# A change to a kernel

A Trainium2 kernel in raw Bass. Each change is traced through the code before it is run; then its result is given, and at the end why.

## The inputs

From the reference program:

~~~python
D_MODEL = 1024
BATCH = 1
SEQ = 128
DEPTH = 1
DEC_BATCH = 1
DEC_SEQ = 1024
PAST_LEN = 256
GRID_W = 64
W_A = 256
W_B = 256
W_C = 512
HEAD_C = 64
H_C = W_C // HEAD_C
D_MIX = W_A + W_B + W_C
CONV_A = 3
CONV_B = 31
LORA_W = 64
LORA_A = 64
N_DIR = 2
OFF_B = 4 * W_A
OFF_C = OFF_B + 3 * W_B
SHIFT_W = 3 * W_C + N_DIR * LORA_W + N_DIR * LORA_A
OFF_G = OFF_C + SHIFT_W
D_IN = OFF_G + W_C
RMS_EPS = 1e-6
LN_EPS = 1e-5
GN_EPS = 64e-5
kernel_name = "hybrid_conv_rwkv7_flow_step"
_drawn_inputs = setup_inputs
def setup_inputs(seed: int = 0) -> dict:
    key = jax.random.key(seed)
    ks = jax.random.split(key, 32)
    nrm = lambda i, shape, s: jax.random.normal(ks[i], shape, jnp.float32) * s
    L = DEPTH
    return {
        'x_prompt': nrm(0, (BATCH, SEQ, D_MODEL), 1.0),
        'x_sample': nrm(1, (DEC_BATCH, DEC_SEQ, D_MODEL), 1.0),
        'c': nrm(2, (DEC_BATCH, D_MODEL), 1.0),
        'state_rwkv': nrm(3, (DEC_BATCH, DEPTH, N_DIR, H_C, HEAD_C, HEAD_C), 0.3),
        'c_ctx': nrm(4, (D_MODEL,), 1.0),
        'ada_w': nrm(5, (L, D_MODEL, 3 * D_MODEL), 0.5 * D_MODEL ** -0.5),
        'ada_b': nrm(6, (L, 3 * D_MODEL), 0.02),
        'g_pre': 1.0 + nrm(7, (L, D_MODEL), 0.05),
        'g_post': 1.0 + nrm(8, (L, D_MODEL), 0.05),
        'w_in': nrm(9, (L, D_MODEL, D_IN), D_MODEL ** -0.5),
        'conv_a': nrm(10, (L, CONV_A, W_A), CONV_A ** -0.5),
        'conv_b': nrm(11, (L, CONV_B, W_B), CONV_B ** -0.5),
        'conv_b_bias': nrm(12, (L, W_B), 0.02),
        'ln_b_g': 1.0 + nrm(13, (L, W_B), 0.05),
        'ln_b_b': nrm(14, (L, W_B), 0.02),
        'mu': jax.random.uniform(ks[15], (L, SHIFT_W), jnp.float32, 0.1, 0.9),
        'w0': jax.random.uniform(ks[16], (L, N_DIR, W_C), jnp.float32, -4.0, 1.0),
        'w2': nrm(17, (L, N_DIR, LORA_W, W_C), 0.1 * LORA_W ** -0.5),
        'a0': nrm(18, (L, N_DIR, W_C), 0.5),
        'a2': nrm(19, (L, N_DIR, LORA_A, W_C), 0.1 * LORA_A ** -0.5),
        'k_k': 0.85 + nrm(20, (L, W_C), 0.05),
        'k_a': 1.0 + nrm(21, (L, W_C), 0.05),
        'r_k': nrm(22, (L, H_C, HEAD_C), 0.1),
        'gn_g': 1.0 + nrm(23, (L, W_C), 0.05),
        'gn_b': nrm(24, (L, W_C), 0.02),
        'w_out': nrm(25, (L, D_MIX, D_MODEL), D_MIX ** -0.5),
    }
def setup_inputs(seed=0):
    import zlib
    import numpy as np
    out = dict(_drawn_inputs(seed))
    spreads = {}
    factors = {'state_rwkv': 7.734,
     'g_post': 3.986,
     'conv_b_bias': 8.0,
     'ln_b_g': 8.0,
     'ln_b_b': 49.869,
     'w2': 4.072,
     'gn_g': 5.306,
     'gn_b': 24.182}
    for name, (base, spread) in spreads.items():
        noise = np.random.default_rng([zlib.crc32(name.encode()), seed]).standard_normal(out[name].shape)
        drawn = base * np.exp(spread * noise) if base else spread * noise
        out[name] = __import__('jax').numpy.asarray(drawn.astype(out[name].dtype))
    for name, factor in factors.items():
        out[name] = (out[name] * factor).astype(out[name].dtype)
    return out
~~~

## The kernel

This version passes the check below. Parts that the changes do not touch are left out, as marked.

~~~python
from contextlib import ExitStack
import concourse.bass as bass
from concourse import mybir
ALU = mybir.AluOpType
ACT = mybir.ActivationFunctionType
F32 = mybir.dt.float32
F32R = mybir.dt.float32r
P = 128
D_MODEL = 1024
KT = D_MODEL // P
SEQ, DEC_SEQ = 128, 1024
GRID_W = 64
ROWS = DEC_SEQ // GRID_W
TP, TS = 2, 132
W = TS + DEC_SEQ + 2
NB = 3
NC = W // NB
# ... lines 18 to 24 left out
RMS_EPS, LN_EPS, GN_EPS, KK_EPS = 1e-6, 1e-5, 64e-5, 1e-12
VEC_ROWS = {}
# ... lines 27 to 30 left out
    VEC_ROWS[_name] = (_n, _rows)
# ... lines 32 to 35 left out
PIECES = [("gc", 14), ("gc", 15), ("u2", 5), ("u1", 4), ("gb", 6), ("xa", 0), ("cg", 2), ("bg", 1), ("ga", 3),
# ... lines 37 to 40 left out
RING = 3
PIECE = 2048
N_ADA = KT
GATE_AFTER = 1
GATES = KT // 2
LOADS = [("ada", k) for k in range(KT)]
for _n in range(len(PIECES)):
# ... lines 48 to 58 stand in the diff
    ctx = ExitStack()
    with ctx:
        def sb(name, *shape):
# ... lines 62 to 73 left out
        ps = ctx.enter_context(nc.psum_tensor("ps", [P, 8, 512], F32))
        gate_dram = nc.dram_tensor("gate_scratch", [2, D_MODEL], F32, kind="Internal").ap()
# ... lines 76 to 80 left out
        zc = sb("zc", 18, W)
        zc_at = place(zc)
        vT, kT, rT, kkT = (zc[:, 4 * n:4 * n + 4, :] for n in range(4))
        lwT, laT = zc[:, 16, :], zc[:, 17, :]
        zflat = zc[:, :, :].rearrange("p a w -> p (a w)")
        xtok = zflat[:, 0:9 * D_MODEL].rearrange("p (i d) -> p i d", i=9)
# ... lines 87 to 95 left out
        shf = sb("shf", KT, 2)
        scl = sb("scl", KT, 2)
# ... lines 98 to 100 left out
        eye = sb("eye", P)
# ... lines 102 to 108 left out
        def carve(start=0):
            at = [start]
# ... lines 111 to 123 left out
        def cols(name):
            return vec[:, VEC_ROWS[name][0]:VEC_ROWS[name][0] + VEC_ROWS[name][1]]
# ... lines 126 to 130 left out
        ring = take(RING, PIECE)
        take(2, PIECE)
        lo2 = take(4, W)
# ... lines 134 to 138 left out
        w_rest = rounded("weights_rest", arena_at, RING, PIECE)
        w_round = rounded("weights_rounded", arena_at + 4 * RING * PIECE, 2, PIECE)
        lo2_r = rounded("input_rest_2", arena_at + 4 * (RING + 2) * PIECE, 4, W)
        kk_r = rounded("input_rest_1", zc_at + 4 * 12 * W, 4, W)
        hi_of_h = rounded("input_rounded", hT_at, KT, W)
        lo_full = [kkT[:, k, :] if k < 4 else lo2[:, k - 4, :] for k in range(KT)]
        lo_of_h = [kk_r[:, k, :] if k < 4 else lo2_r[:, k - 4, :] for k in range(KT)]
        T = zc[:, 0:8, :]
        xa, ya = rT, zc[:, 16:18, :]
# ... lines 148 to 155 stand in the diff
        part1 = ExitStack()
        def sem1(name):
            s = part1.enter_context(nc.semaphore(name))
            sems1.append(s.num)
            return s
# ... lines 161 to 167 stand in the diff
        s_wh = sem1("weights_rounded")
        s_wo1 = sem1("weights_rest_ready")
        s_hf = sem1("hT_copied_full")
        s_hs = [sem1("hT_rest_by_pool"), sem1("hT_rest_by_dve")]
        s_gu = sem1("gate_weights_used")
        s_gr = sem1("gate_row_ready")
        s_gst = sem1("gate_row_stored")
        s_const = sem1("constants_built")
# ... lines 176 to 181 stand in the diff
        s_tm = sem1("tanh_of_modulation")
# ... lines 183 to 195 stand in the diff
        s_gb = sem1("gate_b_ready")
        s_xa = sem1("xa_copied")
        s_cx = sem1("cg_times_xa_ready")
# ... lines 199 to 217 left out
        s_kp = sem1("kk_deviation_spread")
        s_kn = sem1("kk_normalised")
        s_gc = sem1("gate_c_ready")
# ... lines 221 to 226 stand in the diff
            return ps[:, NB * (j % 2):NB * (j % 2) + NB, 0:NC]
        def as3(a):
            return a.rearrange("p (n w) -> p n w", n=NB)
        def read_by(j):
            i = j - TILES.index(TILES[j])
            if TILES[j] == "u2":
                i += TILES.count("gc")
            return {"u2": s_th, "u1": s_glu, "gb": s_gb, "xa": s_xa, "cg": s_cx, "bg": s_bg, "ga": s_ya,
                    "mix": s_raw, "gc": s_gc}[TILES[j]], i + 1
        with nc.Block() as block:
            @block.sync
            def _(sp):
                def flat(a):
                    names = "abcd"[:len(a.shape)]
                    return a if len(names) == 1 else a.rearrange(f"{' '.join(names)} -> ({' '.join(names)})")
                def load_ada(k):
                    sp.dma_start(ring[:, k % RING, :], ada_w[0, k * P:(k + 1) * P, 0:2048]).then_inc(s_wl[k % RING], 16)
# ... lines 244 to 255 stand in the diff
                    sp.dma_start(mix_dram[first:first + 2].rearrange("m p w -> p m w"), tiles).then_inc(spilled, 16)
                for n, (kind, k) in enumerate(LOADS):
                    if n >= RING:
                        before, m = LOADS[n - RING]
                        used, per = {"ada": (s_wu, 1), "gate": (s_gu, 1), "z": (s_z, 2)}[before]
                        sp.wait_ge(used, per * (m + 1))
                    slot = ring[:, n % RING, :]
                    if kind == "ada":
                        if k >= RING:
                            load_ada(k)
                    elif kind == "gate":
                        sp.dma_start(slot.rearrange("p (k n) -> p k n", k=2),
                                     ada_w[0, 2 * k * P:2 * (k + 1) * P, 2048:3072].rearrange("(k p) n -> p k n", p=P)).then_inc(s_wl[n % RING], 16)
                    else:
                        at = 256 * PIECES[k][1]
# ... lines 271 to 283 stand in the diff
                        spill(6, T[:, 6:8, :], s_gc, 4, s_sg)
                    if (kind, k) == ("z", MIX0 // 2 + RING):
# ... lines 286 to 292 stand in the diff
            @block.gpsimd
            def _(pool):
                n_pool = [0]
                def link(ins):
# ... lines 297 to 302 stand in the diff
                    m = blocks[:, l, :].rearrange("p (n b) -> p n b", b=b)
                    link(pool.affine_select(out=m, in_=m, compare_op=ALU.is_ge, fill=0.0, base=0,
                                            pattern=[[-b, P // b], [0, b]], channel_multiplier=1))
                    link(pool.affine_select(out=m, in_=m, compare_op=ALU.is_ge, fill=0.0, base=b - 1,
                                            pattern=[[b, P // b], [0, b]], channel_multiplier=-1))
                    if l == 0:
                        pool.tensor_copy(eye[:, :], blocks[:, 0, :]).then_inc(s_const, 1)
# ... lines 310 to 319 left out
                for d in range(2):
                    for half in range(2):
                        r = slice(64 * half, 64 * half + 64)
                        for slot, kind in enumerate((0, 1, 0)):
                            link(pool.tensor_copy(tri[r, d, slot, :], triw[r, 2 * d + kind, r]))
                for n, e in enumerate((RMS_EPS, LN_EPS, KK_EPS, GN_EPS)):
                    pool.memset(epst[:, n:n + 1], e)
                link(pool.memset(back, 0.0))
# ... lines 328 to 353 stand in the diff
                            pool.wait_ge(s_mix, m)
                        pool.wait_ge(s_raw, m + 1)
# ... lines 356 to 391 stand in the diff
                    if a:
                        act.wait_ge(s_ks, NB * a)
                    act.activation(zc[:, 17, :], kT[:, a, :], ACT.Square, scale=col("k_k", a)).then_inc(s_kq, 1)
                    r = slice(32 * a, 32 * a + 32)
                    for n in range(NB):
                        act.wait_ge(s_ks, NB * a + n + 1)
                        act.activation(kn[r, n * NC:(n + 1) * NC], ps[r, 6 + n % 2, 0:NC], ACT.Sqrt,
                                       bias=epst[r, 2:3]).then_inc(s_kd, 1)
                def layer_norm():
                    for n in range(NB):
                        cut = slice(n * NC, (n + 1) * NC)
                        act.wait_ge(s_lx, n + 1)
                        act.activation(T[:, 2:4, cut], T[:, 0:2, cut], ACT.Square).then_inc(s_lq, 1)
                        act.wait_ge(s_lv, n + 1)
                        act.activation(raw[:, 0, cut], ps[:, 7, 0:NC], ACT.Sqrt, bias=epst[:, 1:2]).then_inc(s_ls, 1)
                    for g in range(2):
                        act.wait_ge(s_lr, g + 1)
                        act.activation(T[:, 2 + g, :], T[:, g, :], ACT.Tanh, scale=0.5).then_inc(s_lt, 1)
                round_weights(1)
                for j, kind in enumerate(TILES):
# ... lines 412 to 415 left out
                    if kind == "u2":
                        act.activation(as3(T[:, h, :]), z, ACT.Tanh, scale=0.5).then_inc(s_th, 1)
                    elif kind == "gb":
                        if h == 0:
                            act.wait_ge(s_sg, 32)
                        act.activation(as3(T[:, 6 + h, :]), z, ACT.Tanh, scale=0.5).then_inc(s_th, 1)
                    elif kind == "xa":
                        act.activation(as3(xa[:, h, :]), z, ACT.Copy).then_inc(s_xa, 1)
                    elif kind == "ga":
                        act.activation(as3(xa[:, 2 + h, :]), z, ACT.Tanh, scale=0.5).then_inc(s_th, 1)
                    elif kind == "mix":
# ... lines 427 to 435 left out
                        act.activation(as3(raw[:, i % 2, :]), z, ACT.Copy).then_inc(s_raw, 1)
                    elif kind == "gc":
                        act.activation(as3(T[:, 4 + i, :]), z, ACT.Tanh, scale=0.5).then_inc(s_th, 1)
# ... lines 439 to 448 left out
            def _(pe):
                pe.wait_ge(s_const, 1)
                pe.wait_ge(s_c, 32)
# ... lines 452 to 479 stand in the diff
                        cut = slice(n * NC, (n + 1) * NC)
                        if n == 0:
# ... lines 482 to 484 left out
                        pe.matmul(ps[:, 6, 0:NC], ones[:, :], T[:, 4, cut], start=True, stop=False)
                        pe.matmul(ps[:, 6, 0:NC], ones[:, :], T[:, 5, cut], start=False, stop=True).then_inc(s_lm, 1)
                    if step > 0:
# ... lines 488 to 493 left out
                        pe.matmul(ps[:, 7, 0:NC], ones[:, :], T[:, 3, cut], start=False, stop=True).then_inc(s_lv, 1)
                def kk_norm(a):
                    pe.wait_ge(s_kq, a + 1)
                    for n in range(NB):
                        if n == 2:
                            pe.wait_ge(s_kd, NB * a + 1)
                        elif a:
                            pe.wait_ge(s_kd, NB * a)
                        pe.matmul(ps[32 * a:32 * a + 32, 6 + n % 2, 0:NC], heads[:, 48:80], zc[:, 17, n * NC:(n + 1) * NC],
                                  start=True, stop=True).then_inc(s_ks, 1)
                pe.wait_ge(s_const, 2)
                pe.wait_ge(s_w2, 32)
                for j in range(len(TILES)):
                    p = j // 2
                    cut = slice(P * (j % 2), P * (j % 2) + P)
# ... lines 509 to 525 stand in the diff
                        if b == NB - 1:
                            last.then_inc(s_z, 1)
                        if j == MIX0 or (j == MIX0 + 1 and b == 0):
                            layer_norm(NB * (j - MIX0) + b)
                        if MIX0 + 6 <= j <= MIX0 + 9 and b == 0:
                            kk_norm(j - MIX0 - 6)
                    g = p - GATE_AFTER
# ... lines 533 to 542 stand in the diff
                for a in range(PAIRS):
                    for n in range(NB):
                        at = NB * a + n
                        if at >= 2:
                            pe.wait_ge(s_kn, at - 1)
                        pe.matmul(ps[:, 6 + at % 2, 0:NC], back[:, a, :], kn[:, n * NC:(n + 1) * NC],
                                  start=True, stop=True).then_inc(s_kp, 1)
            @block.vector
            def _(dve):
                n_dve = [0]
                def link(ins):
                    n_dve[0] += 1
                    ins.then_inc(s_dve, 1)
                    dve.wait_ge(s_dve, n_dve[0])
                dve.wait_ge(s_ct, 1)
                dve.tensor_copy(vec[:, 0:N_C], ps[:, 5, 0:N_C]).then_inc(s_vc, 1)
                dve.wait_ge(s_vc, 1)
                dve.wait_ge(s_tm, 1)
# ... lines 561 to 572 stand in the diff
                dve.tensor_scalar(cb[:, :], ps[:, 7, 0:N_CB], 0.5, None, ALU.mult)
                dve.wait_ge(s_vc, 2)
                dve.tensor_scalar(cah[:, :], cols("conv_a"), 0.5, None, ALU.mult)
                dve.tensor_scalar(hmu[:, :], cols("mu"), 0.5, None, ALU.mult)
                dve.tensor_scalar(hka[:, :], cols("k_a"), 0.5, None, ALU.mult)
                dve.tensor_scalar(oka[:, :], cols("k_a"), -0.5, 1.0, ALU.mult, ALU.add)
# ... lines 579 to 600 stand in the diff
                assert sum(taps_after.values()) == 2 * CONV_B
                taps_done = [0]
                def conv_some(n):
                    for _ in range(n):
# ... lines 605 to 610 left out
                def conv_taps(g, first, last):
                    x, o = T[:, 2 + g, :], T[:, 4 + g, :]
                    order = [CONV_B // 2] + [t for t in range(CONV_B) if t != CONV_B // 2]
                    for t in order[first:last]:
# ... lines 615 to 619 left out
                        for at, n, step in ((TP, SEQ, 1), (TS, ROWS, GRID_W)):
                            lo, hi = max(0, -off), min(n, n - off)
# ... lines 622 to 624 left out
                            done = dve.scalar_tensor_tensor(out=o[:, a:b], in0=x[:, a + off * step:b + off * step], scalar=w,
# ... lines 626 to 630 left out
                def conv_a_half(g):
# ... lines 632 to 634 left out
                    for t, off in ((0, -1), (2, 1)):
# ... lines 636 to 638 left out
                        lo, hi = max(0, -off), GRID_W - max(0, off)
                        link(dve.scalar_tensor_tensor(out=og[:, :, lo:hi], in0=xg[:, :, lo + off:hi + off], scalar=w,
                                                      in1=og[:, :, lo:hi], op0=ALU.mult, op1=ALU.add))
                def layer_norm():
                    for n in range(NB):
                        cut = slice(n * NC, (n + 1) * NC)
                        dve.wait_ge(s_lm, n + 1)
                        dve.tensor_tensor(T[:, 0:2, cut], T[:, 4:6, cut],
                                          ps[:, 6, 0:NC].unsqueeze(1).to_broadcast([P, 2, NC]), ALU.subtract).then_inc(s_lx, 1)
# ... lines 648 to 651 left out
                    for g in range(2):
                        dve.tensor_scalar(T[:, g, :], T[:, g, :], col("ln_b_g", g), col("ln_b_b", g),
                                          ALU.mult, ALU.add).then_inc(s_lr, 1)
# ... lines 655 to 660 left out
                def kk_ready():
                    for at in range(NB * PAIRS):
                        a, cut = at // NB, slice(at % NB * NC, at % NB * NC + NC)
                        dve.wait_ge(s_kp, at + 1)
                        dve.scalar_tensor_tensor(out=kkT[:, a, cut], in0=kT[:, a, cut], scalar=col("k_k", a),
                                                 in1=ps[:, 6 + at % 2, 0:NC], op0=ALU.mult, op1=ALU.mult).then_inc(s_kn, 1)
                for j, kind in enumerate(TILES):
                    h, z = j % 2, zbanks(j)
# ... lines 669 to 675 stand in the diff
                    if kind == "u1":
                        dve.wait_ge(s_th, 5 + h)
                        dve.scalar_tensor_tensor(out=as3(T[:, 2 + h, :]), in0=as3(T[:, h, :]), scalar=1.0, in1=z,
                                                 op0=ALU.add, op1=ALU.mult).then_inc(s_glu, 1)
                    elif kind == "gb":
                        dve.wait_ge(s_th, 7 + h)
                        dve.scalar_tensor_tensor(out=as3(T[:, 6 + h, :]), in0=as3(T[:, 6 + h, :]), scalar=1.0, in1=z,
                                                 op0=ALU.add, op1=ALU.mult).then_inc(s_gb, 1)
                    elif kind == "cg":
# ... lines 685 to 691 stand in the diff
                    elif kind == "ga":
                        dve.wait_ge(s_th, 9 + h)
                        link(dve.scalar_tensor_tensor(out=as3(xa[:, 2 + h, :]), in0=as3(xa[:, 2 + h, :]), scalar=1.0, in1=z,
                                                      op0=ALU.add, op1=ALU.mult))
                        dve.wait_ge(s_bg, h + 1)
                        dve.tensor_tensor(ya[:, h, :], ya[:, h, :], xa[:, 2 + h, :], ALU.mult).then_inc(s_ya, 1)
                    elif kind == "mix":
# ... lines 699 to 702 left out
                        dve.scalar_tensor_tensor(out=o, in0=nsum[:, 1:W - 1], scalar=hmu[:, i:i + 1], in1=o,
                                                 op0=ALU.mult, op1=ALU.add).then_inc(s_mix, 1)
                        if i == 11:
                            dve.wait_ge(s_kd, NB * PAIRS)
                            dve.reciprocal(kn, kn).then_inc(s_kr, 1)
                    elif kind == "gc":
                        dve.wait_ge(s_th, i + 1)
                        dve.scalar_tensor_tensor(out=as3(T[:, 4 + i, :]), in0=as3(T[:, 4 + i, :]), scalar=1.0, in1=z,
                                                 op0=ALU.add, op1=ALU.mult).then_inc(s_gc, 1)
# ... lines 712 to 777 left out
        lo, hi = slice(0, 64), slice(64, 128)
# ... lines 779 to 809 left out
        def flat(t):
            return t.rearrange("p d a c -> p (d a) c")
# ... lines 812 to 816 left out
        with nc.Block() as block:
            @block.sync
            def _(sp):
                for d in DIRS:
                    for g, r in enumerate(HALVES):
                        sp.dma_start(sio[r, d], state_in[d, g]).then_inc(q_sl, 16)
                sp.wait_ge(q_fc, 1)
                for d in DIRS:
                    for g, r in enumerate(HALVES):
                        sp.dma_start(state_out[d, g], sio[r, d]).then_inc(q_ns, 16)
                sp.wait_ge(q_ns, 64)
            @block.tensor
            def _(pe):
# ... lines 830 to 993 left out
            def _(act):
                def stage_lora(n):
                    earlier(act, q_lora, 2 * n)
                    for which, src in enumerate((lwT, laT)):
                        for d, r in enumerate(HALVES):
                            act.activation(ls[r, which, r], src[r, STARTS[n][d]:STARTS[n][d] + C], ACT.Copy).then_inc(q_stage, 1)
                def decay_tanh(n):
                    act.wait_ge(q_xw, n + 1)
                    act.activation(xw, xw, ACT.Tanh, scale=0.5).then_inc(q_tw, 1)
                    act.wait_ge(q_tw, n + 1)
                    act.activation(xw, xw, ACT.Copy, bias=1.0).then_inc(q_p1, 1)
                def rate_tanh(n):
                    act.wait_ge(q_xa, n + 1)
                    act.activation(av, av, ACT.Tanh, scale=0.5).then_inc(q_ta, 1)
                def key_factor(n):
# ... lines 1009 to 1011 left out
                    for a in range(PAIRS):
                        act.activation(kd[:, :, a, :], av[:, :, a, :], ACT.Identity, bias=oka[:, a:a + 1],
                                       scale=hka[:, a:a + 1]).then_inc(q_f, 1)
# ... lines 1015 to 1089 left out
            def _(pool):
# ... lines 1091 to 1135 left out
            def _(dve):
# ... lines 1137 to 1165 left out
                def over_decay(n, slot):
                    src, ready, count, done = ((av, q_b, 2 * (n + 1), q_bN), (kd, q_kd, 2 * (n + 1), q_kN))[slot]
# ... lines 1168 to 1190 left out
                def transpose_x(n, l):
                    dve.wait_ge(q_Q, 5 * n + l)
                    dve.transpose(flat(X), flat(bank(1))).then_inc(q_X, 1)
# ... lines 1194 to 1269 left out
        XO = 3
# ... lines 1271 to 1282 left out
        WO_ORDER = (2, 3, 0, 1)
        REST_OF_WO_BY = (0, 1, 1, 1)
# ... lines 1285 to 1331 left out
        with nc.Block() as block:
            @block.sync
            def _(sp):
# ... lines 1335 to 1341 left out
                for c in range(WO_PARTS):
                    at = 2 * P * WO_ORDER[c]
# ... lines 1344 to 1361 left out
            def _(pe):
# ... lines 1363 to 1400 left out
                def output(i):
                    pe.wait_ge(f_yl, needs[i])
                    at = first_col[i]
                    if i >= 2:
                        pe.wait_ge(s_og, i - 1)
                    for n in range(8):
                        k = 2 * WO_ORDER[n // 2] + n % 2
                        if i == 0 and n % 2 == 0:
                            by = REST_OF_WO_BY[n // 2]
# ... lines 1410 to 1412 left out
                        hi, rest = (yab_hi, yab_lo) if k < 4 else (y_hi, y_lo)
                        hi, rest = (v[:, k % 4, at:at + P] for v in (hi, rest))
# ... lines 1415 to 1433 left out
            def _(act):
# ... lines 1435 to 1437 left out
                def deviation(b):
                    act.wait_ge(f_pv, 4 * b + 4)
                    if b:
                        act.wait_ge(f_pr, 4 * b)
                    n = width(CUTS[b])
                    act.activation(sd[:, 0:n], ps[:, 6, 0:n], ACT.Sqrt, bias=epst[:, 3:4], scale=1.0 / HEAD).then_inc(f_sd, 1)
# ... lines 1444 to 1447 left out
                def mean_square(i):
# ... lines 1449 to 1452 left out
                    act.activation(gout[:, i % 2, :], ps[:, b:b + 2, :].rearrange("p b n -> p (b n)"), ACT.Square,
                                   accum_out=ss2[:, i:i + 1]).then_inc(s_oq, 1)
# ... lines 1455 to 1499 left out
            def _(pool):
# ... lines 1501 to 1514 left out
            def _(dve):
# ... lines 1516 to 1536 left out
                def finish(i):
                    b, slot = 2 * (i % 2), i % XO
# ... lines 1539 to 1595 left out
~~~

## The check

Each version is built for the chip and then run in the instruction-level simulator with its race detector on. The run must end, and the outputs must be finite and agree with the reference within bounds. A version can fail by a data race, a semaphore race, a deadlock, NaN or inf, wrong values, a read of memory that it has not written, or a refusal by the build. The simulator fills memory that was never written with NaN and refuses most reads of bytes that still belong to an earlier tile. The race detector takes semaphore waits and drains, with what follows from them, as order. Queue order serves between TensorE's matmuls and transposes, except in the row-tile case below; on another engine it does not order a compute instruction's write after an earlier compute instruction's read, whatever the distance. It also counts as data races, when nothing orders them, two engines on one PSUM bank and 32-partition quadrant, reads included; two matmuls from different row tiles of one tiling mode into one bank and quadrant; and two Pool instructions in which different Q7 cores both read or both write the same 16 partitions, the cores being counted from each operand's start partition. A wait on an engine's compute instruction covers its earlier compute instructions. Most reads of SBUF or PSUM bytes last written under another tensor's name are refused, padding included.

## Change 1, to the kernel above

~~~diff
--- before.py
+++ after.py
@@ -48,11 +48,14 @@
     LOADS.append(("z", _n))
     if 0 <= _n - GATE_AFTER < GATES:
         LOADS.append(("gate", _n - GATE_AFTER))
-HT_BANKS = [(k, TP, P, 0, 0) for k in range(KT)] + \
-           [(k, TS + 512 * g, 512, 1 + 4 * g, 1) for g in range(2) for k in range(KT)]
-REST_BY = [1 if n % 5 in (1, 3) else 0 for n in range(len(HT_BANKS))]
+GROUPS = ((0,), (1, 2), (3, 4), (5, 6), (7, 8))
+H_CUTS = [(n, k) for n in range(NB) for k in range(KT)]
+EVICT_BY = [1, 1, 1, 1, 1, 0, 0, 0, 0]
+REST_BY = [[0, 1, 0, 1, 0, 1, 0, 1], [0, 1, 0, 1, 0, 1, 0, 1], [0, 1, 0, 1, 0, 1, 0, 1]]
 def rests(by, n):
-    return REST_BY[:n].count(by)
+    return sum(row.count(by) for row in REST_BY[:n])
+def evicted(by, i):
+    return 2 * EVICT_BY[:i + 1].count(by)
 def hybrid_step_kernel(nc, x_prompt, x_sample, c, state_rwkv, c_ctx, ada_w, ada_b, g_pre, g_post, w_in,
                        conv_a, conv_b, conv_b_bias, ln_b_g, ln_b_b, mu, w0, w2, a0, a2, k_k, k_a,
                        r_k, gn_g, gn_b, w_out, y_prompt, y_sample, new_state):
@@ -148,8 +151,8 @@
         va, vb = raw[:, 0, 0:P], raw[:, 0, P:2 * P]
         junk = kn[:, 16:16 + D_MODEL]
         spare = rT.rearrange("p a w -> p (a w)")
-        row, adab = spare[0:2, 0:2048], spare[0:2, 2048:4096]
-        grow, gpost = zc[0:2, 16, 0:D_MODEL], zc[0:2, 17, 0:D_MODEL]
+        row, adab = spare[:, 0:512], spare[:, 512:1024]
+        grow, gpost = zc[:, 16, 0:256], zc[:, 17, 0:256]
         blocks = raw[:, 1, 0:7 * P].rearrange("p (l j) -> p l j", l=7)
         triw = nsum[:, 0:4 * P].rearrange("p (l j) -> p l j", l=4)
         ss, rs = small[:, 0:9], small[:, 9:18]
@@ -161,7 +164,7 @@
         sems1 = []
         s_vec = sem1("vectors_landed")
         s_w2 = sem1("lora_landed")
-        s_x = [sem1(f"x_landed_{i}") for i in range(3)]
+        s_x = [sem1(f"x_landed_{g}") for g in range(len(GROUPS))]
         s_adab = sem1("ada_b_landed")
         s_wl = [sem1(f"weights_landed_{i}") for i in range(RING)]
         s_wu = sem1("weights_used")
@@ -176,6 +179,8 @@
         s_pool = sem1("pool_chain")
         s_dve = sem1("dve_chain")
         s_c = sem1("modulation_landed")
+        s_clear = sem1("row_buffers_cleared")
+        s_pclear = sem1("row_banks_cleared")
         s_ct = sem1("modulation_transposed")
         s_vt = sem1("vectors_transposed")
         s_vc = sem1("vectors_copied")
@@ -183,13 +188,15 @@
         s_smod = sem1("silu_of_modulation")
         s_row = sem1("ada_rows_copied")
         s_at = sem1("ada_transposed")
-        s_sc = sem1("scale_shift_ready")
         s_ss = sem1("squares_summed")
         s_ms = sem1("mean_square_ready")
         s_sd = sem1("x_deviation_ready")
         s_xn = sem1("x_normalised")
         s_xt = sem1("x_transposed")
-        s_ha = sem1("hT_written_by_act")
+        s_xc = [sem1("xT_copied_by_act"), sem1("xT_copied_by_dve")]
+        s_w0 = sem1("first_half_of_first_weights_rounded")
+        s_r0 = sem1("first_half_of_first_weights_rest_ready")
+        s_ha = sem1("hT_rounded")
         s_z = sem1("tile_projected")
         s_th = sem1("tanh_ready")
         s_glu = sem1("glu_ready")
@@ -221,6 +228,13 @@
         s_sa = sem1("ya_spilled")
         s_sb = sem1("yb_spilled")
         s_sg = sem1("gate_c_spilled")
+        def xT_half(i, half):
+            at = TP if i == 0 else TS + P * (i - 1)
+            return (kkT, lo2)[half][:, 0:4, at:at + P]
+        def xbank(i, half):
+            return ps[:, 1 + 2 * (i % 2) + half, :]
+        def inside(n):
+            return max(TP, NC * n), min(W - 2, NC * (n + 1))
         def dest(m):
             return zc[:, m + 8 if m < 4 else m if m < 8 else m - 8 if m < 12 else m + 4, :]
         def zbanks(j):
@@ -244,12 +258,18 @@
                 given = {"c_ctx": c_ctx, "c": c, "g_pre": g_pre, "conv_b_bias": conv_b_bias, "ln_b_g": ln_b_g,
                          "ln_b_b": ln_b_b, "mu": mu, "w0": w0, "a0": a0, "k_k": k_k, "k_a": k_a, "r_k": r_k,
                          "gn_g": gn_g, "gn_b": gn_b, "conv_a": conv_a}
+                xs = x_sample[0].rearrange("(i p) d -> p i d", p=P)
+                for name in ("c_ctx", "c"):
+                    r0, n = VEC_ROWS[name]
+                    sp.dma_start(va[r0:r0 + n, :], flat(given[name]).rearrange("(r p) -> r p", p=P)).then_inc(s_c, 16)
+                sp.dma_start(xtok[:, 0, :], x_prompt[0]).then_inc(s_x[0], 16)
+                for g, tiles in enumerate(GROUPS[1:]):
+                    sp.dma_start(xtok[:, tiles[0]:tiles[-1] + 1, :], xs[:, tiles[0] - 1:tiles[-1], :]).then_inc(s_x[g + 1], 16)
+                for k in range(RING):
+                    load_ada(k)
                 for name, (r0, n) in VEC_ROWS.items():
-                    sp.dma_start(va[r0:r0 + n, :], flat(given[name]).rearrange("(r p) -> r p", p=P)).then_inc(
-                        s_c if name in ("c_ctx", "c") else s_vec, 16)
-                    if name == "c":
-                        for k in range(RING):
-                            load_ada(k)
+                    if name not in ("c_ctx", "c"):
+                        sp.dma_start(va[r0:r0 + n, :], flat(given[name]).rearrange("(r p) -> r p", p=P)).then_inc(s_vec, 16)
                 sp.dma_start(vb[0:N_CB, :], conv_b.rearrange("a j (h p) -> (a j h) p", p=P)).then_inc(s_vec, 16)
                 def spill(first, tiles, ready, count, spilled):
                     sp.wait_ge(ready, count)
@@ -271,13 +291,15 @@
                         sp.dma_start(slot.rearrange("p (k n) -> p k n", k=KT),
                                      w_in[0, :, at:at + 256].rearrange("(k p) n -> p k n", p=P)).then_inc(s_wl[n % RING], 16)
                     if n == 0:
+                        sp.wait_ge(s_clear, 1)
                         for s in range(2):
-                            sp.dma_start(adab[s:s + 1, :], ada_b[:, 0:2048]).then_inc(s_adab, 16)
-                            sp.dma_start(grow[s:s + 1, :], ada_b[:, 2048:3072]).then_inc(s_adab, 16)
-                            sp.dma_start(gpost[s:s + 1, :], g_post).then_inc(s_adab, 16)
+                            sp.dma_start(adab[s:P:32, :], ada_b[:, 0:2048].rearrange("o (b n) -> (o b) n", n=512)).then_inc(s_adab, 16)
+                            sp.dma_start(grow[s:P:32, :], ada_b[:, 2048:3072].rearrange("o (b n) -> (o b) n", n=256)).then_inc(s_adab, 16)
+                            sp.dma_start(gpost[s:P:32, :], g_post.rearrange("o (b n) -> (o b) n", n=256)).then_inc(s_adab, 16)
                     if (kind, k) == ("z", GATE_AFTER + GATES + 2):
                         sp.wait_ge(s_gr, 1)
-                        sp.dma_start(gate_dram, grow).then_inc(s_gst, 16)
+                        for s in range(2):
+                            sp.dma_start(gate_dram[s:s + 1, :].rearrange("o (b n) -> (o b) n", n=256), grow[s:P:32, :]).then_inc(s_gst, 16)
                     if (kind, k) == ("z", 4):
                         spill(4, T[:, 4:6, :], s_gc, 2, s_sg)
                     if (kind, k) == ("z", 5):
@@ -286,7 +308,7 @@
                         spill(0, ya, s_ya, 2, s_sa)
                     if (kind, k) == ("z", MIX0 // 2 + RING + 1):
                         spill(2, T[:, 6:8, :], s_yb, 2, s_sb)
-                sp.wait_ge(s_gst, 16)
+                sp.wait_ge(s_gst, 32)
                 sp.wait_ge(s_sg, 32)
                 sp.wait_ge(s_sa, 16)
                 sp.wait_ge(s_sb, 16)
@@ -297,6 +319,9 @@
                     n_pool[0] += 1
                     ins.then_inc(s_pool, 1)
                     pool.wait_ge(s_pool, n_pool[0])
+                pool.memset(adab, 0.0)
+                pool.memset(grow, 0.0)
+                pool.memset(gpost, 0.0).then_inc(s_clear, 1)
                 link(pool.memset(blocks, 1.0))
                 for l in range(7):
                     b = 1 << l
@@ -328,26 +353,31 @@
                 link(pool.affine_select(out=back, in_=back, compare_op=ALU.not_equal, fill=1.0, base=0,
                                         pattern=[[-32, 4], [-16, 2], [0, HEAD]], channel_multiplier=1))
                 link(pool.memset(kn[:, 0:16], 0.0))
-                for a in (0, TS - 2, W - 2):
+                for v in (kkT, lo2):
+                    pool.memset(v[:, 0:4, TS - 2:TS], 0.0)
+                for a in (0, W - 2):
                     for v, n in ((hi_of_h, KT), (kk_r, 4), (lo2_r, 4)):
                         last = pool.tensor_copy(v[:, :, a:a + 2], kn[:, 0:2 * n].rearrange("p (k c) -> p k c", c=2))
                 last.then_inc(s_const, 1)
-                def split_rest(p):
-                    slot = ring[:, LOADS.index(("z", p)) % RING, :]
-                    pool.wait_ge(s_wh, p + 1)
-                    pool.tensor_tensor(w_rest[:, LOADS.index(("z", p)) % RING, :], slot,
-                                       w_round[:, p % 2, :].bitcast(F32), ALU.subtract).then_inc(s_wo1, 1)
-                for n, (k, at, w, _, s) in enumerate(HT_BANKS):
-                    if n == KT + 2:
-                        split_rest(0)
-                    if REST_BY[n] != 0:
+                def split_rest(p, cut):
+                    slot = ring[:, LOADS.index(("z", p)) % RING, cut]
+                    return pool.tensor_tensor(w_rest[:, LOADS.index(("z", p)) % RING, cut], slot,
+                                              w_round[:, p % 2, cut].bitcast(F32), ALU.subtract)
+                pool.wait_ge(s_w0, 1)
+                split_rest(0, slice(0, PIECE // 2)).then_inc(s_r0, 1)
+                pool.wait_ge(s_wh, 1)
+                split_rest(0, slice(PIECE // 2, PIECE)).then_inc(s_wo1, 1)
+                for at, (n, k) in enumerate(H_CUTS):
+                    if REST_BY[n][k] != 0:
                         continue
-                    pool.wait_ge(s_hf, n + 1)
-                    pool.tensor_tensor(lo_of_h[k][:, at:at + w], lo_full[k][:, at:at + w], hi_of_h[:, k, at:at + w].bitcast(F32),
+                    lo, hi = inside(n)
+                    pool.wait_ge(s_ha, at + 1)
+                    pool.tensor_tensor(lo_of_h[k][:, lo:hi], lo_full[k][:, lo:hi], hi_of_h[:, k, lo:hi].bitcast(F32),
                                        ALU.subtract).then_inc(s_hs[0], 1)
                 for j in range(len(TILES)):
                     if j % 2 == 0 and j // 2 + 1 < len(PIECES):
-                        split_rest(j // 2 + 1)
+                        pool.wait_ge(s_wh, j // 2 + 2)
+                        split_rest(j // 2 + 1, slice(0, PIECE)).then_inc(s_wo1, 1)
                     m = j - MIX0
                     if m >= 0:
                         if m:
@@ -356,36 +386,47 @@
                         pool.tensor_tensor(nsum[:, 1:W - 1], raw[:, m % 2, 0:W - 2], raw[:, m % 2, 2:W], ALU.add).then_inc(s_sum, 1)
             @block.scalar
             def _(act):
-                xs = x_sample[0].rearrange("(i p) d -> p i d", p=P)
-                act.dma_start(xtok[:, 0, :], x_prompt[0]).then_inc(s_x[0], 16)
-                act.dma_start(xtok[:, 1:5, :], xs[:, 0:4, :]).then_inc(s_x[1], 16)
-                act.dma_start(xtok[:, 5:9, :], xs[:, 4:8, :]).then_inc(s_x[2], 16)
                 act.dma_start(w2s[:, :], w2.rearrange("a n r d -> (a n r) d")).then_inc(s_w2, 16)
                 act.dma_start(a2s[:, :], a2.rearrange("a n r d -> (a n r) d")).then_inc(s_w2, 16)
                 act.wait_ge(s_vc, 1)
                 act.activation(small[:, 18:34], vec[:, 0:16], ACT.Tanh, scale=0.5).then_inc(s_tm, 1)
+                def deviation(g):
+                    a, b = GROUPS[g][0], GROUPS[g][-1] + 1
+                    act.wait_ge(s_ms, g + 1)
+                    act.activation(ss[:, a:b], ss[:, a:b], ACT.Sqrt).then_inc(s_sd, 1)
+                def evict(i):
+                    for half in range(2):
+                        act.wait_ge(s_xt, 2 * i + half + 1)
+                        act.activation(xT_half(i, half), xbank(i, half).rearrange("p (k t) -> p k t", k=4),
+                                       ACT.Copy).then_inc(s_xc[0], 1)
+                for g, tiles in enumerate(GROUPS):
+                    act.wait_ge(s_x[g], 16)
+                    for i in tiles:
+                        if i:
+                            act.wait_ge(s_ss, i)
+                        act.activation(junk, xtok[:, i, :], ACT.Square, accum_out=ss[:, i:i + 1]).then_inc(s_ss, 1)
+                    if g:
+                        deviation(g - 1)
+                deviation(len(GROUPS) - 1)
                 for i in range(9):
-                    if i in (0, 1, 5):
-                        act.wait_ge(s_x[(0, 1, 5).index(i)], 16)
-                    if i:
-                        act.wait_ge(s_ss, i)
-                    act.activation(junk, xtok[:, i, :], ACT.Square, accum_out=ss[:, i:i + 1]).then_inc(s_ss, 1)
-                act.wait_ge(s_ms, 1)
-                act.activation(ss, ss, ACT.Sqrt).then_inc(s_sd, 1)
-                act.wait_ge(s_sc, 1)
+                    if EVICT_BY[i] == 0:
+                        evict(i)
+                act.wait_ge(s_const, 2)
                 def round_weights(p):
                     n = LOADS.index(("z", p))
                     act.wait_ge(s_wl[n % RING], 16 * (n // RING + 1))
                     if p >= 2:
                         act.wait_ge(s_z, 2 * (p - 1))
                     act.activation(w_round[:, p % 2, :], ring[:, n % RING, :], ACT.Copy).then_inc(s_wh, 1)
-                for n in range(len(HT_BANKS)):
-                    if n == KT:
-                        round_weights(0)
-                    k, at, w, _, s = HT_BANKS[n]
-                    act.wait_ge(s_xt, n + 1)
-                    act.activation(hi_of_h[:, k, at:at + w], ps[:, n % 8, 0:w], ACT.Identity,
-                                   bias=shf[:, k, s:s + 1], scale=scl[:, k, s:s + 1]).then_inc(s_ha, 1)
+                at = LOADS.index(("z", 0))
+                act.wait_ge(s_wl[at % RING], 16 * (at // RING + 1))
+                for half in range(2):
+                    r = slice(half * PIECE // 2, (half + 1) * PIECE // 2)
+                    act.activation(w_round[:, 0, r], ring[:, at % RING, r], ACT.Copy).then_inc((s_w0, s_wh)[half], 1)
+                for at, (n, k) in enumerate(H_CUTS):
+                    lo, hi = inside(n)
+                    act.wait_ge(s_hf, at + 1)
+                    act.activation(hi_of_h[:, k, lo:hi], lo_full[k][:, lo:hi], ACT.Copy).then_inc(s_ha, 1)
                 def kk_norm(a):
                     act.wait_ge(s_mix, 5 + a)
                     act.wait_ge(s_sa, 16)
@@ -452,28 +493,38 @@
                 pe.transpose(ps[:, 5, 0:N_C], va[0:N_C, :], eye[0:N_C, 0:N_C]).then_inc(s_ct, 1)
                 pe.wait_ge(s_smod, 1)
                 mods = smod[:, :].rearrange("p (s k) -> p k s", k=KT)
-                for k in range(KT):
+                def transpose_x(i):
+                    pe.wait_ge(s_xn, i + 1)
+                    if i >= 2:
+                        pe.wait_ge(s_xc[EVICT_BY[i - 2]], evicted(EVICT_BY[i - 2], i - 2))
+                    for half in range(2):
+                        for m in range(4):
+                            k = 4 * half + m
+                            last = pe.transpose(xbank(i, half)[:, P * m:P * m + P], xtok[:, i, P * k:P * k + P], eye[:, :])
+                        last.then_inc(s_xt, 1)
+                def modulate(k):
                     pe.wait_ge(s_wl[k % RING], 16 * (k // RING + 1))
                     for b in range(4):
-                        last = pe.matmul(ps[0:2, b, :], mods[:, k, :], ring[:, k % RING, 512 * b:512 * b + 512],
+                        last = pe.matmul(ps[32 * b:32 * b + 2, 0, :], mods[:, k, :], ring[:, k % RING, 512 * b:512 * b + 512],
                                          start=(k == 0), stop=(k == KT - 1))
                     last.then_inc(s_wu, 1)
+                for i in range(5):
+                    transpose_x(i)
+                pe.wait_ge(s_pclear, 1)
+                modulate(0)
+                for k in (1, 2):
+                    transpose_x(2 * k + 3)
+                    transpose_x(2 * k + 4)
+                    modulate(k)
                 pe.wait_ge(s_vec, 16 * (len(VEC_ROWS) - 1))
                 pe.transpose(ps[:, 6, 0:N_VEC], va[0:N_VEC, :], eye[0:N_VEC, 0:N_VEC]).then_inc(s_vt, 1)
                 pe.transpose(ps[:, 7, 0:N_CB], vb[0:N_CB, :], eye[0:N_CB, 0:N_CB]).then_inc(s_vt, 1)
+                for k in range(3, KT):
+                    modulate(k)
                 pe.wait_ge(s_row, 1)
-                for m in range(16):
-                    last = pe.transpose(ps[:, 4, 2 * m:2 * m + 2], row[:, P * m:P * m + P], eye[0:2, 0:2])
+                for m in range(4):
+                    last = pe.transpose(ps[:, 5, P * m:P * m + P], row[:, P * m:P * m + P], eye[:, :])
                 last.then_inc(s_at, 1)
-                pe.wait_ge(s_xn, 9)
-                for n, (k, at, w, i0, _) in enumerate(HT_BANKS):
-                    if n == 4:
-                        pe.wait_ge(s_sc, 1)
-                    if n >= 8:
-                        pe.wait_ge(s_hf, n - 7)
-                    for i in range(w // P):
-                        last = pe.transpose(ps[:, n % 8, P * i:P * i + P], xtok[:, i0 + i, P * k:P * k + P], eye[:, :])
-                    last.then_inc(s_xt, 1)
                 def layer_norm(step):
                     if step < NB:
                         n = step
@@ -509,17 +560,20 @@
                     w_hi = w_round[:, p % 2, :].rearrange("p (k n) -> p k n", k=KT)
                     w_lo = w_rest[:, LOADS.index(("z", p)) % RING, :].rearrange("p (k n) -> p k n", k=KT)
                     if j % 2 == 0:
-                        pe.wait_ge(s_wh, p + 1)
-                        pe.wait_ge(s_wo1, p + 1)
+                        if p:
+                            pe.wait_ge(s_wo1, p + 1)
+                        else:
+                            pe.wait_ge(s_r0, 1)
                     if j >= 2:
                         pe.wait_ge(*read_by(j - 2))
                     for b in range(NB):
                         o, cols_b = ps[:, NB * (j % 2) + b, 0:NC], slice(NC * b, NC * (b + 1))
-                        if j == 0 and b < 2:
-                            pe.wait_ge(s_hf, (2 * KT + 1, len(HT_BANKS))[b])
-                            for by in range(2):
-                                pe.wait_ge(s_hs[by], rests(by, (2 * KT, len(HT_BANKS))[b]))
                         for k in range(KT):
+                            if j == 0:
+                                by = REST_BY[b][k]
+                                pe.wait_ge(s_hs[by], rests(by, b) + REST_BY[b][:k + 1].count(by))
+                                if b == 0 and k == KT // 2:
+                                    pe.wait_ge(s_wo1, 1)
                             pe.matmul(o, w_hi[:, k, cut], hi_of_h[:, k, cols_b], start=(k == 0), stop=False)
                             pe.matmul(o, w_hi[:, k, cut], lo_of_h[k][:, cols_b], start=False, stop=False)
                             last = pe.matmul(o, w_lo[:, k, cut], hi_of_h[:, k, cols_b], start=False, stop=(k == KT - 1))
@@ -533,10 +587,12 @@
                     if j % 2 and 0 <= g < GATES:
                         n = LOADS.index(("gate", g))
                         pe.wait_ge(s_wl[n % RING], 16 * (n // RING + 1))
+                        if g == 0:
+                            pe.wait_ge(s_pclear, 2)
                         for k in (2 * g, 2 * g + 1):
-                            for b in range(2):
-                                at = D_MODEL * (k % 2) + 512 * b
-                                last = pe.matmul(ps[0:2, 6 + b, :], mods[:, k, :], ring[:, n % RING, at:at + 512],
+                            for b in range(4):
+                                at = D_MODEL * (k % 2) + 256 * b
+                                last = pe.matmul(ps[32 * b:32 * b + 2, 6, 0:256], mods[:, k, :], ring[:, n % RING, at:at + 256],
                                                  start=(k == 0), stop=(k == KT - 1))
                         last.then_inc(s_gu, 1)
                 pe.wait_ge(s_kr, 1)
@@ -561,12 +617,26 @@
                 link(dve.scalar_tensor_tensor(out=smod[:, :], in0=small[:, 18:34], scalar=1.0, in1=vec[:, 0:16],
                                               op0=ALU.add, op1=ALU.mult))
                 dve.tensor_scalar(smod[:, :], smod[:, :], 0.5, None, ALU.mult).then_inc(s_smod, 1)
-                dve.wait_ge(s_ss, 9)
-                dve.tensor_scalar(ss, ss, 1.0 / D_MODEL, RMS_EPS, ALU.mult, ALU.add).then_inc(s_ms, 1)
-                dve.wait_ge(s_sd, 1)
-                link(dve.reciprocal(rs, ss))
-                for i in range(9):
-                    dve.tensor_scalar(xtok[:, i, :], xtok[:, i, :], rs[:, i:i + 1], None, ALU.mult).then_inc(s_xn, 1)
+                dve.memset(ps[:, 0, :], 0.0).then_inc(s_pclear, 1)
+                def evict(i):
+                    for half in range(2):
+                        dve.wait_ge(s_xt, 2 * i + half + 1)
+                        dve.tensor_copy(xT_half(i, half), xbank(i, half).rearrange("p (k t) -> p k t", k=4)).then_inc(s_xc[1], 1)
+                for g in range(len(GROUPS) + 2):
+                    if g < len(GROUPS):
+                        a, b = GROUPS[g][0], GROUPS[g][-1] + 1
+                        dve.wait_ge(s_ss, b)
+                        dve.tensor_scalar(ss[:, a:b], ss[:, a:b], 1.0 / D_MODEL, RMS_EPS, ALU.mult, ALU.add).then_inc(s_ms, 1)
+                    if 1 <= g <= len(GROUPS):
+                        a, b = GROUPS[g - 1][0], GROUPS[g - 1][-1] + 1
+                        dve.wait_ge(s_sd, g)
+                        link(dve.reciprocal(rs[:, a:b], ss[:, a:b]))
+                        for i in GROUPS[g - 1]:
+                            dve.tensor_scalar(xtok[:, i, :], xtok[:, i, :], rs[:, i:i + 1], None, ALU.mult).then_inc(s_xn, 1)
+                    if g >= 2:
+                        for i in GROUPS[g - 2]:
+                            if EVICT_BY[i] == 1:
+                                evict(i)
                 dve.wait_ge(s_vt, 1)
                 dve.tensor_copy(vec[:, N_C:], ps[:, 6, N_C:N_VEC]).then_inc(s_vc, 1)
                 dve.wait_ge(s_vt, 2)
@@ -579,22 +649,33 @@
                 dve.tensor_scalar(omu[:, :], cols("mu"), -1.0, 1.0, ALU.mult, ALU.add)
                 dve.wait_ge(s_wu, KT)
                 dve.wait_ge(s_adab, 96)
-                dve.tensor_tensor(row, ps[0:2, 0:4, :].rearrange("p b n -> p (b n)"), adab, ALU.add).then_inc(s_row, 1)
+                dve.tensor_tensor(row, ps[:, 0, :], adab, ALU.add).then_inc(s_row, 1)
+                dve.memset(ps[:, 6, 0:256], 0.0).then_inc(s_pclear, 1)
                 dve.wait_ge(s_at, 1)
-                cols4 = ps[:, 4, 0:32].rearrange("p (m s) -> p m s", s=2)
-                dve.tensor_copy(shf[:, :, :], cols4[:, 0:KT, :])
-                dve.scalar_tensor_tensor(out=scl[:, :, :], in0=cols4[:, KT:, :], scalar=1.0,
-                                         in1=cols("g_pre").unsqueeze(2).to_broadcast([P, KT, 2]),
-                                         op0=ALU.add, op1=ALU.mult).then_inc(s_sc, 1)
-                dve.wait_ge(s_sc, 1)
-                for n in range(len(HT_BANKS)):
-                    k, at, w, _, s = HT_BANKS[n]
-                    dve.wait_ge(s_ha, n + 1)
-                    dve.tensor_scalar(lo_full[k][:, at:at + w], ps[:, n % 8, 0:w], scl[:, k, s:s + 1], shf[:, k, s:s + 1],
-                                      ALU.mult, ALU.add).then_inc(s_hf, 1)
-                    if REST_BY[n] == 1:
-                        dve.wait_ge(s_hf, n + 1)
-                        dve.tensor_tensor(lo_of_h[k][:, at:at + w], lo_full[k][:, at:at + w], hi_of_h[:, k, at:at + w].bitcast(F32),
+                rows4 = ps[:, 5, :].rearrange("p (m b r) -> p b m r", m=4, b=4)
+                dve.tensor_copy(shf[:, :, :].rearrange("p (b m) s -> p b m s", b=2), rows4[:, 0:2, :, 0:2])
+                for b in range(2):
+                    scaled = dve.scalar_tensor_tensor(out=scl[:, 4 * b:4 * b + 4, :], in0=rows4[:, 2 + b, :, 0:2], scalar=1.0,
+                                                      in1=cols("g_pre")[:, 4 * b:4 * b + 4].unsqueeze(2).to_broadcast([P, 4, 2]),
+                                                      op0=ALU.add, op1=ALU.mult)
+                link(scaled)
+                for by in range(2):
+                    dve.wait_ge(s_xc[by], evicted(by, 8))
+                for n in range(NB):
+                    for k in range(KT):
+                        lo, hi = inside(n)
+                        if n == 0:
+                            dve.tensor_scalar(lo_full[k][:, TP:TP + SEQ], lo_full[k][:, TP:TP + SEQ], scl[:, k, 0:1],
+                                              shf[:, k, 0:1], ALU.mult, ALU.add)
+                            lo = TS
+                        dve.tensor_scalar(lo_full[k][:, lo:hi], lo_full[k][:, lo:hi], scl[:, k, 1:2], shf[:, k, 1:2],
+                                          ALU.mult, ALU.add).then_inc(s_hf, 1)
+                    for k in range(KT):
+                        if REST_BY[n][k] != 1:
+                            continue
+                        lo, hi = inside(n)
+                        dve.wait_ge(s_ha, KT * n + k + 1)
+                        dve.tensor_tensor(lo_of_h[k][:, lo:hi], lo_full[k][:, lo:hi], hi_of_h[:, k, lo:hi].bitcast(F32),
                                           ALU.subtract).then_inc(s_hs[1], 1)
                 U1 = TILES.index("u1")
                 taps_after = dict(zip(range(U1, MIX0), (5, 6, 6, 6, 7, 7, 3, 3, 6, 6, 4, 3)))
@@ -669,7 +750,7 @@
                     i = j - TILES.index(kind)
                     if j == 2 * (GATE_AFTER + GATES):
                         dve.wait_ge(s_gu, GATES)
-                        link(dve.tensor_tensor(grow, ps[0:2, 6:8, :].rearrange("p b n -> p (b n)"), grow, ALU.add))
+                        link(dve.tensor_tensor(grow, ps[:, 6, 0:256], grow, ALU.add))
                         dve.tensor_tensor(grow, grow, gpost, ALU.mult).then_inc(s_gr, 1)
                     if kind in ("u1", "gb", "cg", "bg", "ga", "gc"):
                         dve.wait_ge(s_z, j + 1)
@@ -685,7 +766,7 @@
                         dve.wait_ge(s_xa, h + 1)
                         dve.tensor_tensor(as3(xa[:, h, :]), as3(xa[:, h, :]), z, ALU.mult).then_inc(s_cx, 1)
                         dve.wait_ge(s_cx, h + 1)
-                        dve.wait_ge(s_gst, 16)
+                        dve.wait_ge(s_gst, 32)
                         conv_a_half(h)
                     elif kind == "bg":
                         dve.tensor_tensor(as3(ya[:, h, :]), as3(ya[:, h, :]), z, ALU.mult).then_inc(s_bg, 1)
~~~

### Trace

1. The hunks, in order.
- Constants: `GROUPS`, `H_CUTS` (24 cuts), `EVICT_BY`, `REST_BY`, `evicted`.
- `row`, `adab` become [128,512] in `rT`; `grow`, `gpost` become [128,256] in `zc` rows 16, 17.
- Semaphores: five `s_x`; new `s_clear`, `s_pclear`, `s_xc`, `s_w0`, `s_r0`; `s_sc` removed.
- Helpers `xT_half`, `xbank` (banks 1 to 4), `inside`.
- SP: takes the x loads; bias rows go to partitions `s:P:32`; two gate stores; `s_gst` 32.
- Pool: three clears, pad memset, split first weight rest, new rest loop.
- ACT: grouped squares, evictions 5 to 8, halved rounding, copy to `hi_of_h`.
- PE: `transpose_x`, `modulate` in bank 0, row transposes in bank 5, per-k waits, gate in bank 6.
- DVE: two PSUM memsets, grouped norm, evictions 0 to 4, in-place scale and shift, gate add.

2. Can the front end block?
- ACT: square 0; squares 1, 2, `deviation(0)`; and so on to squares 7, 8, `deviation(3)`, `deviation(4)`.
- DVE g=0 waits `s_ss` 1. g=1 waits `s_ss` 3 and `s_sd` 1, then normalises tile 0. g=2 waits 5 and 2, normalises 1, 2 and evicts 0.
- g=4 waits 9 and 4, normalises 5, 6 and evicts 3, 4. g=5 normalises 7, 8.
- `deviation(g)` needs `s_ms` g+1, which needs only squares issued before it.
- PE tile 2 waits `s_xc[1]` 2, tile 4 waits 6, tile 5 waits 8, tile 6 waits 10. Tiles 7, 8 wait `s_xc[0]` 2 and 4.
- Each eviction needs only `s_xt` of its own tile. Totals are 10 and 8, matching `evicted(by, 8)`.
- ACT then waits `s_wl[2]` 48 (load index 8, after ada 2 and 5). SP issues it after `s_wu` 6, and PE needs nothing more from ACT to reach that. No cycle forms.

3. Banks 1 to 4. Tile 5 uses banks 3, 4. ACT reads bank 3 after `s_xt` 11 while PE writes bank 4. DVE's reads of tile 3 in those banks precede PE's wait on `s_xc[1]` 8. Do the projection matmuls hit a bank still being read? The first one waits `s_hs[0]` 1, behind `s_ha` 1, `s_hf` 1 and DVE's `wait_ge(s_xc[by], evicted(by, 8))`. That chain also covers DVE's earlier reads of banks 0 and 5.

4. Bank 0. `dve.memset(ps[:, 0, :], 0.0)` is a 4-byte write, and `pe.wait_ge(s_pclear, 1)` precedes `modulate(0)`. The second `s_pclear` increment comes after `s_wu` 8, so only the first can meet that wait. Four groups now share the bank, each with `start=(k == 0)`: does one clear another's bits? The Trainium skill, "PSUM — Partial Sum Buffer", states that a start clears bits over the bank only on the quadrants written, and leaves data in place. The outputs start at partitions 0, 32, 64, 96, one quadrant each. The other partitions keep the zeros that DVE reads after `s_wu` 8. The interleaved transposes target banks 1 to 4, 6 and 7. All four matmuls contract over 128 rows, so they share one row tile.

5. Banks 5 and 6.
- The row transposes wait `s_row`, which DVE increments after its early read of bank 5.
- The bank 6 memset follows DVE's own read `ps[:, 6, N_C:N_VEC]`; `dve.wait_ge(s_vc, 2)` lies between them.
- Gate matmuls run at j = 3, 5, 7, 9, the first after `s_pclear` 2, again one quadrant per b.
- DVE reads columns 0:256 at j=10 after `s_gu` 4, and all of them were cleared.

6. Strided DMAs. `adab[s:P:32, :]` names partitions s, 32+s, 64+s, 96+s against a [4,512] source. The partition step sits in dim 0. The Trainium skill, "DMA: Bandwidth & Descriptors", says the partition is taken from dim 0 and warns only of partition steps in later dims; here the later dim is a contiguous run inside the row. The s=0 and s=1 transfers name different partitions. `sp.wait_ge(s_clear, 1)` is on the last memset and covers the two before it. Six DMAs give 96 and two stores give 32, equal to the waits. `s_vec` receives `len(VEC_ROWS)` − 2 + 1 DMAs, as PE expects.

7. Layouts.
- `row[32b+s, n]` is feature 512b+n. After transposing, column 128m+32b+s of partition p holds feature 512b+128m+p.
- `rows4` as "p b m r" gives shift k = 4b+m for b = 0, 1 and scale from b = 2, 3, matching `shf` and `scl[:, 4b:4b+4]`.
- Gate: `at = D_MODEL * (k % 2) + 256 * b` matches `grow` row 32b+s and the store's `n=256`.
- `xs[:, 0:2]` feeds tiles 1, 2 and `xs[:, 6:8]` feeds 7, 8.
- `xT_half(8, ·)` covers columns 1028:1156, ending at W−2.

8. Names and first reads. `xtok` ends at element 9216, under 8·1158 = 9264, so `kkT` (rows 12 to 15) and `rT` are free of it. `inside` gives 2:386, 386:772, 772:1156. Cut 0 includes pad 130:132: who writes it under the plain names? Pool's memset on `kkT` and `lo2` does, covered by the later `s_const` increment, and ACT has `wait_ge(s_const, 2)`. Pool and DVE read the pad after `s_ha`. The matmuls read `hi_of_h` and `lo_of_h`: columns 0:2 and 1156:1158 come from the Pool copies, the rest from the cuts, all under the rounded names. The remaining `take` lines are left out, so overlaps with `lo2` are not traced.

9. Same-engine hazards.
- DVE scales in place what it evicted, after `s_xc[1]` 10.
- `link(scaled)` covers the `shf` copy.
- The prompt `tensor_scalar` has no increment, but the next one's `s_hf` covers it.
- DVE's rest overwrites columns that ACT read, after `s_ha` `KT*n+k+1`.
- Cut n+1 touches columns disjoint from Pool's cut n.
- `ss` columns pass ACT, DVE, ACT, DVE through `s_ss`, `s_ms`, `s_sd`; `junk` is chained by `s_ss`.
- The added Pool operands start at partition 0 and span 128, so each core keeps its own partitions.

10. Weights and rests. A half is 1024 elements, k = 0 to 3. PE waits `s_r0` 1, then `s_wo1` 1 at k=4. Pool's first half overwrites slot elements 0:1024 after `s_w0` while ACT reads 1024:2048. `s_wh` is 1 after the second half and 2 after `round_weights(1)`, matching `j // 2 + 2`. The dropped `pe.wait_ge(s_wh, …)` follows from `s_wo1`. Rest waits: b=0, k=0 gives Pool 1; b=1, k=3 gives DVE 6; b=2, k=7 gives DVE 12, its total. The removed `s_sc` waits are replaced by `link(scaled)`, the `s_hf` chain of step 3, and the fact that ACT no longer reads `scl`.

11. No fault was followed to a failure. The riskiest new accesses are the read of pad 130:132, closed by `act.wait_ge(s_const, 2)`, and the bank 6 memset, closed by `dve.wait_ge(s_vc, 2)` and `pe.wait_ge(s_pclear, 2)`. Remaining doubt lies with the partition-stepped DMAs. The version is expected to pass.

Verdict before the run: it passes the check (chance of passing: 80 in 100).

### Result

The version passed the check.

## Why change 1 passed

A near version read memory that it had not written, or went out of bounds:

~~~text
RuntimeError: Attempt to read data for sbuf tensor zc (id: 7) accessed memory that's potentially conflicting with
  - input_rest_1_52 (line 74, 
~~~

From that version to this one:

~~~diff
--- before.py
+++ after.py
@@ -354,5 +354,7 @@
                                         pattern=[[-32, 4], [-16, 2], [0, HEAD]], channel_multiplier=1))
                 link(pool.memset(kn[:, 0:16], 0.0))
-                for a in (0, TS - 2, W - 2):
+                for v in (kkT, lo2):
+                    pool.memset(v[:, 0:4, TS - 2:TS], 0.0)
+                for a in (0, W - 2):
                     for v, n in ((hi_of_h, KT), (kk_r, 4), (lo2_r, 4)):
                         last = pool.tensor_copy(v[:, :, a:a + 2], kn[:, 0:2 * n].rearrange("p (k c) -> p k c", c=2))
~~~

The weakest place is the pad between prompt and sample, columns 130:132. `inside(0)` gives 2:386, so ACT's new copy reads `lo_full[k][:, lo:hi]` across the pad under the plain names `kkT` (rows 12 to 15 of `zc`) and `lo2`. Neither the evictions nor DVE's scaling write the pad: they cover 2:130 and then start at `TS` = 132.

The rule is the check's, echoed by the message, and not a skill page's: most reads of bytes last written under another tensor's name are refused.

The near version zeroed the pad through `for a in (0, TS - 2, W - 2)`, under `kk_r`, which is `rounded("input_rest_1", zc_at + 4 * 12 * W, 4, W)`. That matches the message: a read of `zc` conflicting with `input_rest_1_52`. The reader is not named; it is likely ACT's copy for k = 0. The kernel before the change had the same loop and was safe, because `HT_BANKS` covered only 2:130, 132:644 and 644:1156.

This version writes the pad with `pool.memset(v[:, 0:4, TS - 2:TS], 0.0)` on `kkT` and `lo2`, and `act.wait_ge(s_const, 2)` orders it before the read. Cut 0 then fills the pad under the rounded names for the matmuls. On a chip the near version would likely read the same zeros (not run).

The trace in hindsight. One clause in step 2 is too strong: `s_ms` g+1 does not need "only squares issued before it". From g = 2 it also stands behind DVE's wait on `s_sd` g−1, and from g = 3 behind DVE's evictions. Those wait only on earlier ACT work and on PE, so no cycle forms and the step's conclusion holds. Step 8 decided it: it saw that cut 0 spans 130:132, asked who writes those columns under the plain names, and found Pool's memset. Step 11 credits only `act.wait_ge(s_const, 2)`; that wait gives the order, while the memset gives the name, and the near version lacked the memset.

Step 8 left overlaps with `lo2` untraced because the `take` lines are left out. Step 10 checked `s_wh` only up to `round_weights(1)`; later calls are not printed. Step 6 closed on the DMA page warning only of later dims. The result settles the `s:P:32` transfers and the `lo2` overlaps for the build and the simulator; on the chip they are not run.

To carry over. When a change widens or re-cuts a read over a buffer that has a second tensor name on the same bytes, list every column of the new range, pads included, and check that its last write before the read is made under the name being read and is ordered by a wait.
